# A change to a kernel

A Trainium2 kernel in raw Bass. Each change is traced through the code before it is run; then its result is given, and at the end why.

## The inputs

From the reference program:

~~~python
D_MODEL = 1024
BATCH = 1
SEQ = 256
DEPTH = 2
N_MIXERS = 2
HEAD_DIM = 64
MEM_LEN = 256
MEM_HEADS = 4
MEM_WIDTH = MEM_HEADS * HEAD_DIM
MIX_WIDTH = D_MODEL - MEM_WIDTH
CONV_WIDTH = 31
MOBA_HEADS = MIX_WIDTH // HEAD_DIM
MOBA_BLOCK = 256
MOBA_TOPK = 3
Q_CHUNK = 64
N_GROUPS = 4
EXPERTS_PER_GROUP = 8
EXPERT_TOPK = 2
D_EXPERT = 512
LN_EPS = 1e-5
DEEPNORM_ALPHA = (2 * DEPTH) ** 0.25
DEEPNORM_BETA = (8 * DEPTH) ** -0.25
N_CONV_LAYERS = (DEPTH + 1) // 2
N_MOBA_LAYERS = DEPTH // 2
ROPE_THETA = 10000.0
NORM_EPS = 1e-6
Q_BLOCK = 128
BIG = 1e9
NSA_HEADS = 8
NSA_KV_GROUPS = 2
NSA_HEADS_PER_GROUP = NSA_HEADS // NSA_KV_GROUPS
CMP_BLOCK = 32
CMP_STRIDE = 16
CMP_HIDDEN = 256
SLC_BLOCK = 64
SLC_TOPK = 16
WINDOW = 512
NSA_WIDTH = NSA_HEADS * HEAD_DIM
NSA_KV_WIDTH = NSA_KV_GROUPS * HEAD_DIM
DIFF_HEADS = 4
DIFF_QK_WIDTH = DIFF_HEADS * 2 * HEAD_DIM
DIFF_V_DIM = 2 * HEAD_DIM
DIFF_WIDTH = DIFF_HEADS * DIFF_V_DIM
SGU_CHUNK = 128
SGU_GROUPS = 4
SGU_WIDTH = 512
def setup_inputs(seed=0):
    out = dict(first_inputs(seed))
    for name, value in second_inputs(seed + 1).items():
        if name != "x":
            out[name + "_2"] = value
    return out
def setup_inputs(seed=0):
    import zlib
    import numpy as np
    out = dict(_drawn_inputs(seed))
    spreads = {}
    factors = {'conv_ln_g': 5.135,
     'conv_ln_b': 3.993,
     'b_rg': 7.473,
     'b_re': 5.455,
     'cmp_pos_k_2': 34.195,
     'cmp_pos_v_2': 3.013,
     'diff_lk1_2': 5.392,
     'diff_lk2_2': 22.432,
     'sgu_norm_2': 7.36,
     'b_merge_2': 8.0,
     'diff_subln_2': 2.715}
    for name, (base, spread) in spreads.items():
        noise = np.random.default_rng([zlib.crc32(name.encode()), seed]).standard_normal(out[name].shape)
        drawn = base * np.exp(spread * noise) if base else spread * noise
        out[name] = __import__('jax').numpy.asarray(drawn.astype(out[name].dtype))
    for name, factor in factors.items():
        out[name] = (out[name] * factor).astype(out[name].dtype)
    return out
~~~

## The kernel

This version passes the check below. Parts that the changes do not touch are left out, as marked.

~~~python
import math
import numpy as np
import concourse.bass as bass
from concourse import mybir
from collections import namedtuple
from contextlib import ExitStack
F = mybir.dt.float32
FR = mybir.dt.float32r
I32 = mybir.dt.int32
ACT = mybir.ActivationFunctionType
ALU = mybir.AluOpType
AX = mybir.AxisListType
# ... lines 13 to 46 left out
    at, cols = {}, []
    k = 0
    for name, a in c.items():
        at[name] = (k, a.shape[1])
# ... lines 51 to 54 left out
    def then_inc(self, sem, by=1):
        return self
# ... lines 57 to 61 left out
class Seq:
# ... lines 63 to 65 left out
    def put(self, *key):
        self.n += 1
        self.names[key] = self.n
        return 1
    def name(self, *key):
        self.names[key] = self.n
    def at(self, *key):
        return 0 if self.known is None else self.known[key]
    def has(self, *key):
        return self.known is not None and key in self.known
    def wait_ge(self, sem, value):
        if value > self.seen.get(id(sem), 0):
            self.e.wait_ge(sem, value)
            self.seen[id(sem)] = value
    def own(self, but=0):
        self.wait_ge(self.done, self.n - but)
# ... lines 82 to 84 left out
        self.before, slot.unit, self.freed, self.after = slot.unit, self, None, None
# ... lines 86 to 94 left out
class Piece:
    def __init__(self, k, unit, ap, hi, lo, before):
        self.k, self.unit, self.ap, self.before = k, unit, ap, before
        a, n = ap.shape[1], ap.shape[2]
        self.a = a
        self.hi, self.lo = (t[:, 0:a * n].rearrange("p (a n) -> p a n", a=a) for t in (hi, lo))
# ... lines 101 to 104 left out
        self.before, self.value, self.need, self.need_a, self.banks, self.turns = None, None, None, None, None, None
# ... lines 106 to 112 left out
def major(w, n0, n1):
    return w.rearrange("(p c) n -> p c n", p=128)[:, :, n0:n1]
def rows(w, n0, n1):
    return w.rearrange("(c p) n -> p c n", p=128)[:, :, n0:n1]
def two(a):
    return a.rearrange("p (t d) -> p t d", t=2)
def eights(a):
    return a[:, 0:2048].rearrange("p (c t) -> p c t", c=8)
def program(nc, I, out):
    const_at, const_np = constants()
    with ExitStack() as ctx:
        def sem(name):
            return ctx.enter_context(nc.semaphore(name))
        def sb(name, n, dt=F, of=ctx):
            return of.enter_context(nc.sbuf_tensor(name, [128, n], dt))
        def scope(*spec):
            with ExitStack() as s2:
                return [sb(name, n, dt, s2) for name, n, dt in spec]
        pe_done, act_done, dve_done, pool_done = (sem(x + "_done") for x in ("pe", "act", "dve", "pool"))
# ... lines 132 to 135 left out
        OVER = ("hot", "hotw", "rows", "rowsin", "g0in", "g0", "g1in", "g1", "u0in", "u0", "u1in", "u1", "silu", "gated",
                "turn", "turned", "d0in", "d0", "d1in", "d1", "y", "back", "added", "rolled", "next")
        over = {x: sem("over_" + x) for x in OVER}
        ring = [Slot(sb(f"ring{i}", UNIT)[:, :], sem(f"ring{i}_in"), sem(f"ring{i}_in2")) for i in range(4)]
        extra = [Slot(None, sem(f"extra{i}_in"), sem(f"extra{i}_in2")) for i in range(4)]
        X = two(sb("X", 2048)[:, :])
        CST = sb("CST", const_np.shape[1])
        EYE, MASK, UNSEEN = (sb(x, n, FR)[:, :] for x, n in (("EYE", 128), ("MASK", 128), ("UNSEEN", 64)))
        SM = sb("SM", 384)
        VT = sb("VT", 132)
        WR = sb("WR", 2 * 8 * 36)
        BR = sb("BR", 72)
        RB = sb("RB", 144)[:, :].rearrange("p (l k n) -> p l k n", l=2, k=2)
        GF = sb("GF", 32)[:, :].rearrange("p (l k c) -> p l k c", l=2, k=2)
        GN = sb("GN", 32)[:, :].rearrange("p (l k c) -> p l k c", l=2, k=2)
        W2 = sb("W2", 512)
        CS = sb("CS", 512)
        FLAG = sb("FLAG", 2, I32)
        NLAM = sb("NLAM", 2)[:, :]
        COS, SIN = CS[:, 0:256], CS[:, 256:512]
        ps = ctx.enter_context(nc.psum_tensor("ps", [128, 8, 512], F))
# ... lines 157 to 180 left out
        def cut(u, ap):
            pool = into["pool"]
            hi, lo, before = pool.pop(0)
            pieces.append(Piece(len(pieces), u, ap, hi, lo, before))
            pool.append((hi, lo, pieces[-1]))
            feeds[into["name"]][1] += 1
            u.freed = [(1, ("lo", pieces[-1].k))]
# ... lines 188 to 198 left out
        def wide(w, lo, hi):
            for n in range(lo, hi, 512):
                dense(major(w, n, min(n + 512, hi)), 8, min(512, hi - n))
        with ExitStack() as b1:
            GB, MK, MV = (sb(x, n, F, b1) for x, n in (("GB", 2048), ("MK", 1024), ("MV", 512)))
# ... lines 204 to 206 left out
            MIX, MOE = [], []
            for l in range(2):
                AR, XH, XL, YH, YL, *W = scope((f"ARm{l}", 11144, F), *[(f"{x}m{l}", 2048, FR) for x in ("XH", "XL", "YH", "YL")],
                                               *[(f"W{x}m{l}{i}", 2048, FR) for x in "HL" for i in range(2)])
                MIX.append((W, (eights(XH), eights(XL)), (YH, YL), AR))
# ... lines 212 to 221 left out
                            cut(u, u.ap[:, :, n:n + 256])
                    wide(w, 512, 768)
                    wide(w, 1280, 1536)
                else:
                    wide(I["moba_w_in"][0], 0, 2560)
                for n in range(0, 1024, 512):
                    dense(rows(I["w_o"][l], n, n + 512), 8, 512)
                t = scope((f"XHe{l}", 2048, FR), (f"XLe{l}", 2048, FR), (f"Ge{l}", 512, FR), (f"CTe{l}", 1024, FR),
                          (f"YHe{l}", 1024, FR), (f"YLe{l}", 1024, FR), (f"ARM{l}", 3464, F),
                          *[(f"rx{l}{i}", UNIT, F) for i in range(4)])
                for i, s in enumerate(extra):
                    s.ap, s.unit = t[7 + i][:, :], None
                k = turn[0] % 4
                slots = extra[:1] + ring[k:] + ring[:k] + extra[1:]
                MU = [[None] * 3 for _ in range(16)]
                order = [(pair, q) for pair in range(14) for q in range(3)]
                order += [(14, 0), (14, 1), (15, 0), (15, 1), (14, 2), (15, 2)]
                for n, (pair, q) in enumerate(order):
                    us = []
                    for x in range(2):
                        e = (l, (2 * pair + x) // 8, (2 * pair + x) % 8)
                        if q < 2:
                            src = major(I[("w_gate", "w_up")[q]][e], 0, 512), 8, 512
                        else:
                            src = I["w_down"][e].rearrange("(p c) n -> p c n", p=128), 4, 1024
                        u = Unit(*src, slots[0], 2 if n == 4 or n > 45 else 1)
                        if slots[0] in extra:
                            u.after = (l, extra.index(slots[0]))
                        slots.append(slots.pop(0))
                        u.freed = [(0, ("moe", l, pair, q, h)) for h in range(2)]
                        us.append(u)
                    loads.extend((u, h) for h in range(us[0].halves) for u in us)
                    MU[pair][q] = us
                _, XP = scope((f"over{l}", 5632, F), (f"XP{l}", 2048, F))
# ... lines 256 to 262 stand in the diff
        k = turn[0] % 4
        into["ring"], WORK = (ring[k:] + ring[:k])[0:3], (ring[k:] + ring[:k])[3].ap
        turn[0] = 0
        for l in range(2):
            with ExitStack() as m:
                O2 = [sb(f"{x}{l}", 3072, FR, m) for x in ("OH", "OL")]
                AB, = scope((f"AB{l}", 10752, F))
                MXH, MXL, AM = scope((f"MXH{l}", 2048, FR), (f"MXL{l}", 2048, FR), (f"AM{l}", 4608, F))
            FH, FL, AF = scope((f"FH{l}", 5632, FR), (f"FL{l}", 5632, FR), (f"AF{l}", 1536, F))
            B2.append((O2, AB, MXH, MXL, AM, FH, FL, AF))
            begin(f"in{l}", CV)
            w = I["w_in_2"][l]
            wide(w, 512, 768)
            wide(w, 0, 512)
            RAWS.append([])
            for k, n in enumerate(("cmp_k_w1_2", "cmp_v_w1_2")):
                u = unit(I[n][l].rearrange("(j p) n -> p j n", p=128), 16, 256)
                u.freed = [(0, ("cmp", l, k))]
                RAWS[l].append(u)
            wide(w, 1280, 1408)
            for lo, hi in ((768, 1280), (1304, 2840), (3352, 3864), (2840, 3352)):
                wide(w, lo, hi)
            for br in range(3):
                for h in range(2):
                    k = 1024 * br + 512 * h
                    wide(I["w_merge_2"][l], k, k + 512)
                    dense(rows(I["w_branch_%s_2" % "abc"[br]][l], 512 * h, 512 * h + 512), 4, 512)
            for n in range(0, 1024, 512):
                dense(rows(I["w_out_2"][l], n, n + 512), 8, 512)
            begin(f"ffn{l}", CV)
            for n in range(0, D_FF, 512):
                for w in ("w_ffn1_2", "w_ffn3_2"):
                    wide(I[w][l], n, min(n + 512, D_FF))
            w2 = rows(I["w_ffn2_2"][l], 0, 1024)
            for c0 in range(0, 22, 4):
# ... lines 298 to 303 left out
        def take(key, i=None):
            if i is None:
                spun[0] += 1
                i = spun[0] % 8
            last = held.get(i)
            if last is not None:
                assert a.known is None or a.has(*last) or v.has(*last), last
                if a.has(*last):
                    p.wait_ge(act_done, a.at(*last))
                if v.has(*last):
                    p.wait_ge(dve_done, v.at(*last))
            held[i], tile_in[key] = key, i
            return banks[i]
        def tile(*key):
            return banks[tile_in[key]]
# ... lines 319 to 327 left out
            while s.made < min(2 * (k + i + 1) + halves, 2 * (k + n)):
                split(pieces[s.made // 2], s.made % 2)
                s.made += 1
        def half(pc, q):
            h = pc.a // 2
            return slice(h, pc.a) if q else slice(0, h)
        def a_split(pc, q):
            cs = half(pc, q)
            landed(a, pc.unit, q)
            if pc.before:
                a.wait_ge(pe_done, p.at("piece", pc.before.k))
            a.e.activation(pc.hi[:, cs], pc.ap[:, cs], ACT.Copy).then_inc(act_done, a.put("hi", pc.k, q))
        def v_split(pc, q):
            cs = half(pc, q)
            v.wait_ge(act_done, a.at("hi", pc.k, q))
            v.e.tensor_tensor(pc.lo[:, cs], pc.ap[:, cs], pc.hi[:, cs].bitcast(F),
                              ALU.subtract).then_inc(dve_done, v.put("lo", pc.k, q))
            v.name("lo", pc.k)
        def a_next(feed, i, halves=2):
            ahead(a, a_split, feed, i, halves)
        def v_next(feed, i, halves=2):
            ahead(v, v_split, feed, i, halves)
        def p_piece(feed, i):
            return pieces[feeds[feed][0] + i]
        def p_half(pc, c):
            p.wait_ge(dve_done, v.at("lo", pc.k, 0 if c < pc.a // 2 else 1))
        def p_feat(key, pc, n0, src, nk=8, bank=None, ready=None):
            o = take(key, bank)[:, 0:256]
            for c in range(nk):
                p_half(pc, c)
                if ready:
                    p.wait_ge(dve_done, v.at(ready, c - c % 2))
                p.e.matmul(o, pc.hi[:, c, n0:n0 + 128], src[0][:, c, :], start=c == 0, stop=False)
                p.e.matmul(o, pc.hi[:, c, n0:n0 + 128], src[1][:, c, :], start=False, stop=False)
# ... lines 362 to 367 stand in the diff
                xh, xl = (s[:, c, t * 128:t * 128 + 128] for s in src)
                p_half(pc, c)
                if ready:
                    p.wait_ge(dve_done, v.at(*ready(c)))
                if between and c == cs[4]:
                    between()
                p.e.matmul(o, xh, pc.hi[:, c, :], start=first and c == cs[0], stop=False)
                p.e.matmul(o, xl, pc.hi[:, c, :], start=False, stop=False)
                m = p.e.matmul(o, xh, pc.lo[:, c, :], start=False, stop=last and c == cs[-1])
            m.then_inc(pe_done, p.put(*key))
            p.name("piece", pc.k)
        def p_transposed(tag, src, ready):
            for t in range(2):
                sv = src[:, t, :].rearrange("p (d c) -> p c d", c=8)
                ready(t)
                for c0 in (0, 4):
                    b = take((tag, t, c0))
                    for c in range(4):
                        m = p.e.transpose(b[:, c * 128:c * 128 + 128], sv[:, c0 + c, :], C("ident"))
                    m.then_inc(pe_done, p.put(tag, t, c0))
        def turned_part(dst, t, c0):
            return dst[:, c0:c0 + 4, 128 * t:128 * t + 128]
        def a_transposed(tag, dst):
            for t in range(2):
                for c0 in (0, 4):
                    pv = tile(tag, t, c0).rearrange("p (c t) -> p c t", c=4)
                    a.wait_ge(pe_done, p.at(tag, t, c0))
                    a.e.activation(turned_part(dst[0], t, c0), pv, ACT.Copy).then_inc(act_done, a.put("hi", tag, t, c0))
        def v_transposed(tag, dst):
            for t in range(2):
                for c0 in (0, 4):
                    pv = tile(tag, t, c0).rearrange("p (c t) -> p c t", c=4)
                    v.wait_ge(act_done, a.at("hi", tag, t, c0))
                    v.e.tensor_tensor(turned_part(dst[1], t, c0), pv, turned_part(dst[0], t, c0).bitcast(F),
                                      ALU.subtract).then_inc(dve_done, v.put(tag, t, c0))
# ... lines 403 to 409 left out
        def v_layer_norm(tag, t, gb, parts, src, between=None):
# ... lines 411 to 418 left out
            v.e.scalar_tensor_tensor(X[:, t, :], src[:, t, :], mv[:, 0:1], GB[:, 0, :], ALU.subtract,
# ... lines 420 to 432 left out
        def v_halves(hi, lo, x):
            v.e.tensor_copy(hi, x).then_inc(dve_done, v.put())
            v.own()
            return v.e.tensor_tensor(lo, x, hi.bitcast(F), ALU.subtract)
# ... lines 437 to 507 left out
        def a_turned(j):
            for t in range(2):
# ... lines 510 to 514 left out
                a.e.activation(j.PT[:, 0:j.heads, 0:nk, 128 * t:128 * t + 128], o,
                               ACT.Copy).then_inc(act_done, a.put("t", j.tag, t))
# ... lines 517 to 634 left out
        ms = tuple(eights(t) for t in MIX[0][2])
        def pe_memory():
# ... lines 637 to 644 left out
            for j in range(2):
                p_feat(("mk", j), pc, j * 128, ms)
# ... lines 647 to 658 left out
        def act_memory():
            a.wait_ge(cst_in, 16)
            a.e.activation(EYE, C("ident"), ACT.Copy).then_inc(act_done, a.put())
            a.e.activation(UNSEEN, C("madd"), ACT.Copy).then_inc(act_done, a.put())
            a.e.activation(MASK, C("before"), ACT.Copy, scale=NEG).then_inc(act_done, a.put("mask"))
# ... lines 664 to 667 left out
            for t in range(2):
                a.wait_ge(pe_done, p.at("mv", t))
                a.e.activation(MV[:, t, :], tile("mv", t)[:, 0:256], ACT.Copy).then_inc(act_done, a.put("mv", t))
# ... lines 671 to 721 left out
        def a_head_upper(j):
            a.wait_ge(pe_done, p.at("out", j.tag))
            a.e.activation(y_part(0, j.part)[0], tile("out", j.tag)[:, 0:256], ACT.Copy).then_inc(act_done, a.put("upper", j.tag))
        def v_head_lower(j):
            hi, lo = y_part(0, j.part)
            v.wait_ge(act_done, a.at("upper", j.tag))
            v.e.tensor_tensor(lo, tile("out", j.tag)[:, 0:256], hi.bitcast(F),
                              ALU.subtract).then_inc(dve_done, v.put("out", j.tag))
            v.name("y0", j.part)
        def v_head_out(l):
            def out(j):
                hi, lo = y_part(l, j.part)
                o = tile("out", j.tag)[:, 0:256]
                v.wait_ge(pe_done, p.at("out", j.tag))
                v_halves(hi, lo, o).then_inc(dve_done, v.put("out", j.tag))
# ... lines 737 to 760 left out
        def pe_conv():
            p.wait_ge(dve_done, v.at("x0", 1, 4))
            for s, n in enumerate(U_ORDER):
                pc = p_piece("mix0", 2 + s // 2)
                p_feat(("u", n), pc, (s % 2) * 128, MIX[0][1], bank=4 + s % 4)
# ... lines 766 to 797 left out
        def act_conv():
# ... lines 799 to 805 left out
            for s, n in enumerate(U_ORDER):
# ... lines 807 to 812 left out
                if n > 11:
                    a.wait_ge(pe_done, p.at("u", n))
                    a.e.activation(QM[0][:, n - 12, :], o, ACT.Copy, scale=SCALE).then_inc(act_done, a.put("u", n))
# ... lines 816 to 843 left out
            a_warm(ACT.Silu)
            for t in range(2):
                ts = slice(128 * t, 128 * t + 128)
                for j in range(6):
                    a.wait_ge(dve_done, v.at("normed", j // 2, t))
                    g_, b_ = VT[:, 6 + j:7 + j], VT[:, 12 + j:13 + j]
                    a.e.activation(SIL[:, j, ts], HC[:, j, ts], ACT.Silu, bias=b_,
                                   scale=g_).then_inc(act_done, a.put("conv out", j, t))
        def dve_conv():
# ... lines 853 to 866 left out
            def gated(j):
# ... lines 868 to 874 left out
            for s, n in enumerate(U_ORDER):
# ... lines 876 to 879 left out
                if 6 <= n < 12:
                    gated(n - 6)
# ... lines 882 to 897 left out
            for n, (k, j) in enumerate(taps_c):
# ... lines 899 to 902 left out
                if n == 10:
                    v.own(1)
                    v.e.tensor_tensor(HC[:, 0:2, :], HC[:, 0:2, :], bc_mid(M0, 2),
                                      ALU.subtract).then_inc(dve_done, v.put("c", 0))
# ... lines 907 to 912 left out
            v.e.tensor_tensor(HC[:, 2, :], HC[:, 2, :], M0, ALU.subtract).then_inc(dve_done, v.put("c", 2))
# ... lines 914 to 924 left out
            v.e.scalar_tensor_tensor(SD, tile("squares")[:, 0:256], 1.0 / 768, SD, ALU.mult,
                                     ALU.subtract).then_inc(dve_done, v.put("conv var"))
            v.name("squares")
            for t in range(2):
                ts = slice(128 * t, 128 * t + 128)
                v.e.tensor_tensor(HC[:, :, ts], HC[:, :, ts], bc_mid(MEAN[:, ts], 6), ALU.subtract).then_inc(dve_done, v.put())
# ... lines 931 to 936 left out
                for i in range(3):
                    hi, lo = (x[:, 512 * i:512 * i + 512].rearrange("p (j t) -> p j t", j=2)[:, :, ts] for x in MIX[0][2])
                    v.wait_ge(act_done, a.at("conv out", 2 * i + 1, t))
                    v_halves(hi, lo, SIL[:, 2 * i:2 * i + 2, ts]).then_inc(dve_done, v.put("y0", 2 * i, t))
                    v.name("y0", 2 * i + 1, t)
        def centred(j, x, ready):
            v.wait_ge(pe_done, ready)
            v.e.scalar_tensor_tensor(HC[:, j, :], x, VT[:, j:j + 1], M0, ALU.add, ALU.subtract).then_inc(dve_done, v.put("c", j))
# ... lines 945 to 955 left out
        def pe_moba():
# ... lines 957 to 960 left out
            for n in range(12):
                if n % 2 == 0:
                    pc = p_piece("mix1", n // 2)
                p_feat(("qk", n), pc, (n % 2) * 128, MIX[1][1])
# ... lines 965 to 969 left out
            for j in range(2):
                p_feat(("qm", j), pc, j * 128, MIX[1][1])
# ... lines 972 to 975 left out
        def act_moba():
# ... lines 977 to 982 left out
            for n in range(12):
                if n % 2 == 0:
                    a_next("mix1", n // 2)
                if n < 6:
                    a.wait_ge(pe_done, p.at("qk", n))
                    a.e.activation(MQ[:, n, :], tile("qk", n)[:, 0:256], ACT.Copy,
                                   scale=SCALE).then_inc(act_done, a.put("qk", n))
            for k in range(3):
                a_next("mix1", 6 + k)
                a.wait_ge(pe_done, p.at("v", k, 1))
                a.e.activation(MVV[:, 1, 256 * k:256 * k + 256], tile("v", k, 1)[:, 0:256],
                               ACT.Copy).then_inc(act_done, a.put("v", k, 1))
            a_next("mix1", 9)
            for j in range(2):
                a.wait_ge(pe_done, p.at("qm", j))
                a.e.activation(QM[1][:, j, :], tile("qm", j)[:, 0:256], ACT.Copy,
# ... lines 999 to 1027 left out
        def pe_out(l):
            ys = tuple(eights(t) for t in MIX[l][2])
# ... lines 1030 to 1057 left out
        def pe_logits(l, t):
            m = moes[l]
            b = take(("logits", l, t))
            for c in range(8):
                if c % 4 == 0:
                    p.wait_ge(act_done, a.at(f"xt{l}", t, c))
                i = p.e.matmul(b[0:36, 0:128], m.wr[:, c, :], m.XT[:, c, t * 128:t * 128 + 128], start=c == 0, stop=c == 7)
# ... lines 1065 to 1072 left out
        def act_raw(l, t):
            m, s = moes[l], small(f"sd{t}", 1)
            x = X[:, t, :]
            for c0 in (0, 4):
                a_plain(turned_part(m.XT, t, c0), tile(f"xt{l}", t, c0).rearrange("p (c t) -> p c t", c=4), f"xt{l}", t, c0)
# ... lines 1078 to 1084 left out
            a.e.activation(m.X[0][:, t, :], m.XP[t], ACT.Copy).then_inc(act_done, a.put("x halves", l, t))
# ... lines 1086 to 1123 left out
        def dve_lower(l, t):
            m = moes[l]
            v.wait_ge(act_done, a.at("x halves", l, t))
            v.e.tensor_tensor(m.X[1][:, t, :], m.XP[t], m.X[0][:, t, :].bitcast(F),
                              ALU.subtract).then_inc(dve_done, v.put("x halves", l, t))
# ... lines 1129 to 1137 left out
        for l in range(2):
# ... lines 1139 to 1149 left out
            m.XT = part(0, 2048).rearrange("p (c t) -> p c t", c=8)
            m.XG = part(0, 2048).rearrange("p (c s) -> p c s", c=8)
            m.J = part(0, 1024)
            m.H, m.HT = part(2048, 512), part(2560, 512).rearrange("p (c s) -> p c s", c=4)
# ... lines 1154 to 1193 left out
        def a_plain(dst, b, *key):
            a.wait_ge(pe_done, p.at(*key))
            a.e.activation(dst, b, ACT.Copy).then_inc(act_done, a.put(*key))
        def v_plain(dst, b, *key):
            v.wait_ge(pe_done, p.at(*key))
            v.e.tensor_copy(dst, b).then_inc(dve_done, v.put(*key))
# ... lines 1200 to 1206 left out
        def dve_route(l):
# ... lines 1208 to 1240 left out
            v.e.tensor_tensor(r.eg, lg, bc_end(r.gm, 4), ALU.subtract).then_inc(dve_done, v.put("eg", l))
# ... lines 1242 to 1247 left out
            v.e.tensor_tensor(r.m2, r.m2, r.m1, ALU.subtract).then_inc(dve_done, v.put("e2", l))
# ... lines 1249 to 1315 left out
        def dve_hot_weights(l, q):
# ... lines 1317 to 1320 left out
            v.e.tensor_tensor(m.GW.rearrange("p t (e s) -> p t e s", e=4),
                              m.G.bitcast(F).rearrange("p t (e s) -> p t e s", e=4),
# ... lines 1323 to 1365 left out
        def act_up(l, pair):
# ... lines 1367 to 1370 left out
            a.e.activation(m.H, tile("up", l, pair, 0), ACT.Silu).then_inc(act_done, a.put("up", l, pair, 0))
        def dve_up(l, pair):
# ... lines 1373 to 1375 left out
            v.e.tensor_tensor(m.H, m.H, tile("up", l, pair, 1), ALU.mult).then_inc(dve_done, v.put("up", l, pair, 1))
        def pe_turn(l, pair):
# ... lines 1378 to 1380 left out
            for c in range(4):
                i = p.e.transpose(b[:, c * 128:c * 128 + 128], m.H.rearrange("p (f c) -> p c f", c=4)[:, c, :], C("ident"))
# ... lines 1383 to 1428 left out
        def dve_down(l, pair, ns=(0, 1)):
            m = moes[l]
            for n in ns:
# ... lines 1432 to 1434 left out
                v.e.scalar_tensor_tensor(m.Y[1][:, k], tile("down", l, pair, n), weight(l, pair), m.Y[0][:, k].bitcast(F),
                                         ALU.mult, ALU.subtract).then_inc(dve_done, v.put("down", l, pair, n))
# ... lines 1437 to 1501 left out
        def dve_moe(l):
# ... lines 1503 to 1514 left out
            for t in range(2):
                v.wait_ge(act_done, a.at("scaled", l, t))
                v.e.scalar_tensor_tensor(X[:, t, :], X[:, t, :], small(f"mv{t}", 2)[:, 0:1], GB[:, 0, :], ALU.subtract,
# ... lines 1518 to 1575 left out
        def dve_angles():
# ... lines 1577 to 1579 left out
            v.e.tensor_tensor(NLAM, l4[:, :, 1], l4[:, :, 0], ALU.subtract).then_inc(dve_done, v.put())
# ... lines 1581 to 1639 left out
        def pe_over(l, some):
# ... lines 1641 to 1644 left out
            with e.If(some > 0):
                over_ready(e, l)
                for r in range(2):
                    with e.Fori(0, 32) as i:
                        step_in(p, "hotw")
                        for c in range(8):
                            for t in range(2):
                                for k in range(2):
                                    e.matmul(banks[c // 4][:, (c % 4) * 128:(c % 4) * 128 + 128],
                                             m.XC[k][:, t, c, :].bitcast(F), o.G[:, t, :], start=t == 0 and k == 0,
# ... lines 1655 to 1666 left out
                        step_in(p, "gated")
                        for c in range(4):
                            z = e.transpose(banks[5][:, c * 128:c * 128 + 128],
                                            m.H.rearrange("p (f c) -> p c f", c=4)[:, c, :], C("ident"))
# ... lines 1671 to 1685 left out
        def act_over(l, some):
# ... lines 1687 to 1692 left out
            with e.If(some > 0):
                over_ready(e, l)
                for r in range(2):
                    with e.Fori(0, 32) as i:
# ... lines 1697 to 1710 left out
                        e.activation(m.H, banks[3], ACT.Silu).then_inc(over["silu"], 1)
# ... lines 1712 to 1718 left out
        def dve_over(l, some):
# ... lines 1720 to 1727 left out
            with e.If(some > 0):
                over_ready(e, l)
                for r in range(2):
# ... lines 1731 to 1735 left out
                    with e.Fori(0, 32) as i:
# ... lines 1737 to 1749 left out
                        step_in(v, "silu")
                        e.tensor_tensor(m.H, m.H, banks[4], ALU.mult).then_inc(over["gated"], 1)
# ... lines 1752 to 1798 left out
        def a_folded(tag, l, k):
            for c0 in range(0, 8, 2):
                a.wait_ge(pe_done, p.at(tag, c0))
                for c in (c0, c0 + 1):
                    a.e.activation(XT[0][:, c, :], tile(tag, c0)[:, 256 * (c % 2):256 * (c % 2) + 256], ACT.Identity, bias=0.0,
                                   scale=GN[:, l, k, c:c + 1]).then_inc(act_done, a.put("hi", tag, c0))
        def v_folded(tag, l, k):
            for c0 in range(0, 8, 2):
                v.wait_ge(act_done, a.at("hi", tag, c0))
                for c in (c0, c0 + 1):
                    v.e.scalar_tensor_tensor(XT[1][:, c, :], tile(tag, c0)[:, 256 * (c % 2):256 * (c % 2) + 256],
                                             GN[:, l, k, c:c + 1], XT[0][:, c, :].bitcast(F), ALU.mult,
                                             ALU.subtract).then_inc(dve_done, v.put(tag, c0))
# ... lines 1812 to 1881 left out
        def o_parts(l, br):
            return tuple(t[:, 1024 * br:1024 * br + 1024].rearrange("p (c t) -> p c t", c=4) for t in B2[l][0])
        def p_rope(key, raw, i=None):
            n = raw.shape[1]
            p.e.matmul(take(key, i)[:, 0:n], C("perm"), raw, start=True, stop=True).then_inc(pe_done, p.put(*key))
        def v_rope(key, raw, dst, tmp, *name):
# ... lines 1888 to 1890 left out
            v.wait_ge(pe_done, p.at(*key))
            v.own()
            v.e.tensor_tensor(side(tmp), side(tile(*key)[:, 0:256 * n]), bc_mid(SIN, n),
                              ALU.mult).then_inc(dve_done, v.put(*key))
            v.e.tensor_tensor(side(dst), side(raw), bc_mid(COS, n), ALU.mult).then_inc(dve_done, v.put())
            v.own()
            v.e.tensor_tensor(dst, dst, tmp, ALU.add).then_inc(dve_done, v.put(*name))
        def twin(x, i):
            return x[:, 2 * i:2 * i + 2, :].rearrange("p j t -> p (j t)")
        N_NORM = ("begin", "ffn norm0")
        def pe_nsa(l):
            n, f = nsas[l], f"in{l}"
            def query(j):
                p_feat(("nq", l, j), p_piece(f, 1 + j // 2), (j % 2) * 128, XT)
# ... lines 1905 to 1913 left out
            for k in range(2):
                p_feat(("blocks", l, k), p_piece(f, 0), 128 * k, XT, ready=N_NORM[l])
# ... lines 1916 to 1923 left out
            p_feat(("gates", l), p_piece(f, 3), 0, XT)
            rope(1)
            pe_hidden_back(l, 1)
            p_feat(("keys", l, 0), p_piece(f, 4), 0, XT)
            pe_gates_back(l)
            pe_compressed_keys(l)
            p_feat(("vals", l, 0), p_piece(f, 4), 128, XT)
            keys_rope(0)
            pe_compressed_values(l)
            p_feat(("keys", l, 1), p_piece(f, 5), 0, XT)
# ... lines 1934 to 1936 left out
            p_feat(("vals", l, 1), p_piece(f, 5), 128, XT, bank=3)
# ... lines 1938 to 2029 left out
        def act_nsa(l):
            n, f = nsas[l], f"in{l}"
            def query(j):
                a.wait_ge(pe_done, p.at("nq", l, j))
                a.e.activation(n.QR[:, j, :], tile("nq", l, j)[:, 0:256], ACT.Copy,
                               scale=SCALE).then_inc(act_done, a.put("nq", l, j))
            def keys(k):
                a.wait_ge(pe_done, p.at("keys", l, k))
                a.e.activation(n.RAW[k], tile("keys", l, k)[:, 0:256], ACT.Copy).then_inc(act_done, a.put("keys", l, k))
            def hidden(k):
# ... lines 2040 to 2042 left out
                a.e.activation(n.HK, tile("hidden", l, k)[:, 0:256], ACT.Copy).then_inc(act_done, a.put("hidden", l, k))
            def vals(k):
                a.wait_ge(pe_done, p.at("vals", l, k))
                a.e.activation(n.VTT[k], tile("vals", l, k)[:, 0:256], ACT.Copy).then_inc(act_done, a.put("vals", l, k))
            def vals_back(k):
                a.wait_ge(pe_done, p.at("vals back", l, k))
                a.e.activation((n.VS, n.VW)[k], tile("vals back", l, k)[:, 0:256].rearrange("p (t d) -> p t d", t=2),
                               ACT.Copy).then_inc(act_done, a.put("vals back", l, k))
# ... lines 2051 to 2063 left out
            a.e.activation(n.GV[0:24, :], tile("gates", l)[0:24, 0:256], ACT.Copy).then_inc(act_done, a.put("gates", l))
# ... lines 2065 to 2075 left out
            for h in range(2):
                for r in range(4):
                    q0 = 32 * r
                    a.e.activation(n.VC[q0:q0 + 32, h, r // 2, (r % 2) * 64:(r % 2) * 64 + 64],
                                   tile("vc", l)[q0:q0 + 32, h * 64:h * 64 + 64],
                                   ACT.Copy).then_inc(act_done, a.put("vc", l))
# ... lines 2082 to 2103 left out
        def dve_nsa(l):
# ... lines 2105 to 2109 left out
            ended(v, *(("ffn", 0) if l else ("moe", 1)))
# ... lines 2111 to 2133 left out
            def out(j):
                if j.br == 2:
                    hi, lo = o_part(l, 0, j.j)
                    v.wait_ge(pe_done, p.at("no", l, j.j))
                    v_halves(hi, lo, tile("no", l, j.j)[:, 0:256]).then_inc(dve_done, v.put("no", l, j.j))
                elif j.j == 0:
                    v.wait_ge(pe_done, p.at("pc", l))
                    v.e.tensor_copy(n.PT, tile("pc", l).rearrange("p (g t) -> p g t", g=2)).then_inc(dve_done, v.put("pc", l))
            v_attend(n.jobs, out, lambda i: dve_diff_in(l, i), True)
        def dve_rows(l):
# ... lines 2144 to 2149 left out
            v.e.tensor_tensor(P, b, bc_end(most, 32), ALU.subtract).then_inc(dve_done, v.put("rows", l))
# ... lines 2151 to 2181 left out
        def a_blocks(l, k):
            a.wait_ge(pe_done, p.at("blocks", l, k))
            for to, x in blocks(l, k):
                a.e.activation(to, x, ACT.Copy).then_inc(act_done, a.put("blocks", l, k))
# ... lines 2186 to 2193 left out
        def a_keys(l, k, K):
# ... lines 2195 to 2197 left out
            for h in range(2):
                r = slice(64 * h, 64 * h + 64)
                a.e.activation(K[r, h, h, :], n.TMP2[r, :], ACT.Copy).then_inc(act_done, a.put("keys in", l, k))
        def pool_nsa(l):
            n = nsas[l]
            ended(g, *(("ffn", 0) if l else ("moe", 1)))
# ... lines 2204 to 2230 left out
        def pe_diff_in(l, i):
# ... lines 2232 to 2235 left out
            if i < 8:
                p_feat(("dqk", l, i), p_piece(f, DIFF + i // 2), (i % 2) * 128, XT, bank=B_FILL)
            else:
                pe_diff_values(l, 0)
        def pe_diff_values(l, k):
            for t in range(2):
                p_toks(("dv", l, k, t), p_piece(f"in{l}", DIFF + 4 + k), t, XT, bank=B_FILL + t)
        def act_diff_in(l, i):
            d, f = diffs[l], f"in{l}"
            if i < 8:
# ... lines 2246 to 2248 left out
                a.e.activation(d.RAW[i % 2], tile("dqk", l, i)[:, 0:256], ACT.Copy,
# ... lines 2250 to 2322 left out
        def pe_sgu_in(l, i):
# ... lines 2324 to 2326 left out
            for x in range(2):
                if 0 < i < 3:
                    p_toks(("sv", l, i - 1, x), p_piece(f, SGU + i - 1), x, XT, bank=B_FILL + x)
                elif i > 2:
                    p_feat(("su", l, 2 * (i - 3) + x), p_piece(f, SGU + i - 1), 128 * x, XT, bank=B_FILL + x)
# ... lines 2332 to 2371 left out
        def pe_gated(l, k):
            s = sgus[l]
            b = take(("gated", l, k))
# ... lines 2375 to 2378 left out
            i.then_inc(pe_done, p.put("gated", l, k))
        def dve_gated(l, k):
            s = sgus[l]
            S = s.S2[:, (k % 2) * 256:(k % 2) * 256 + 256]
            hi, lo = o_part(l, 2, k)
            v.wait_ge(pe_done, p.at("gated", l, k))
            v.own()
            v.e.tensor_tensor(S.rearrange("p (n t) -> p n t", n=2),
                              tile("gated", l, k)[:, 0:256].rearrange("p (n t) -> p n t", n=2),
                              bc_mid(s.BS.rearrange("p (g t) -> p g t", g=4)[:, k, :], 2),
                              ALU.add).then_inc(dve_done, v.put("gated", l, k))
# ... lines 2390 to 2393 left out
            v_halves(hi, lo, S).then_inc(dve_done, v.put("o2", l, k))
# ... lines 2395 to 2443 left out
        def dve_difference(l, k):
            d = diffs[l]
            q = slice(256 * k, 256 * k + 256)
            hi, lo = o_part(l, 1, k)
# ... lines 2448 to 2452 left out
            v_halves(hi, lo, d.R[:, q]).then_inc(dve_done, v.put("o1", l, k))
# ... lines 2454 to 2456 left out
        for l in range(2):
            m = Merge()
            _, _, MXH, MXL, AM, *_ = B2[l]
            m.hi, m.lo = MXH, MXL
            m.MX = AM[:, 0:2048].rearrange("p (c t) -> p c t", c=8)
            m.SG = WORK[:, 1024:3072].rearrange("p (s k t) -> p s k t", s=2, k=4)
# ... lines 2463 to 2466 left out
        def pe_merge(l):
            f = f"in{l}"
            for n in range(6):
                br, hf = n // 2, n % 2
                for j in range(4):
                    if j % 2 == 0:
                        pc = p_piece(f, PIECE[n][j // 2])
                    p_feat(("mg", l, n, j), pc, (j % 2) * 128, XT)
# ... lines 2475 to 2481 left out
                for j in range(4):
                    if j == 0:
                        o_ready(l, br)
                    p_feat(("mb", l, n, j), pc, j * 128, o_parts(l, br), nk=4)
# ... lines 2486 to 2488 left out
            ms_ = tuple(eights(t) for t in (m.hi, m.lo))
# ... lines 2490 to 2495 left out
            for t in range(2):
                p_folded(f"merge norm{l}", t)
            p.name("end", "merge", l)
        PIECE = [[SGU + 4 + 3 * n + q for q in range(3)] for n in range(6)] + [[SGU + 22 + n for n in range(4)]]
        def act_merge(l):
            m, f = merges[l], f"in{l}"
            for n in range(6):
                br, hf, i = n // 2, n % 2, n % 2
                for j in range(4):
# ... lines 2505 to 2514 left out
                    a.e.activation(m.SG[:, i, j, :], tile("mg", l, n, j)[:, 0:256], ACT.Sigmoid,
# ... lines 2516 to 2522 left out
            a_layer_norm(f"merge norm{l}", 0)
            a_next(f"ffn{l}", -1)
            a_layer_norm(f"merge norm{l}", 1)
            a.name("end", "merge", l)
        def dve_merge(l):
# ... lines 2528 to 2532 left out
            for n in range(6):
# ... lines 2534 to 2542 left out
                for j in range(4):
# ... lines 2544 to 2547 left out
                    if br == 0:
                        v.e.tensor_tensor(m.MX[:, c, :], b, m.SG[:, i, j, :],
                                          ALU.mult).then_inc(dve_done, v.put("mb", l, n, j))
                    else:
# ... lines 2552 to 2554 left out
                        v.e.tensor_tensor(m.MB[:, q, :], b, m.SG[:, i, j, :],
# ... lines 2556 to 2571 left out
            for n, t in WO_ORDER:
# ... lines 2573 to 2580 left out
                if n == 3:
                    v_rms(f"merge norm{l}", t, 4)
                    v_scale(f"merge norm{l}", t)
                if (n, t) == (2, 1):
                    v_next(f"ffn{l}", -1)
            v.name("end", "merge", l)
        def dve_mixed(l, c):
            m = merges[l]
            k = slice(256 * c, 256 * c + 256)
            v.wait_ge(pool_done, g.at("mixed", l, 4 + c // 4, c % 4))
            v_halves(m.hi[:, k], m.lo[:, k], m.MX[:, c, :]).then_inc(dve_done, v.put(f"mixed{l}", c))
        def pool_merge(l):
            m = merges[l]
            for n in range(2, 6):
                for j in range(4):
                    c, q = 4 * (n % 2) + j, j % 2
                    g.wait_ge(dve_done, v.at("mb", l, n, j))
                    g.own()
                    g.e.tensor_tensor(m.MX[:, c, :], m.MX[:, c, :], m.MB[:, q, :],
                                      ALU.add).then_inc(pool_done, g.put("mixed", l, n, j))
        class Ffn:
            pass
        ffns = []
        for l in range(2):
            w = Ffn()
            w.H = tuple(t[:, :].rearrange("p (c t) -> p c t", t=256) for t in B2[l][5:7])
            w.SG = B2[l][7][:, 0:1024].rearrange("p (k t) -> p k t", k=4)
            w.FV = B2[l][7][:, 1024:1536].rearrange("p (k t) -> p k t", k=2)
            ffns.append(w)
        W_DOWN = 4 * 5 + 2
        def pe_ffn(l):
            f, w = f"ffn{l}", ffns[l]
            i = 0
            for n, m in enumerate(HALVES):
                for q in ("fg", "fu"):
                    for h in range(m):
# ... lines 2617 to 2623 stand in the diff
                for c in range(2):
                    hi, lo = (x[:, 2 * i + c, t * 128:t * 128 + 128] for x in w.H)
                    wh, wl = (x[:, c, n * 512:n * 512 + 512] for x in (pc.hi, pc.lo))
                    p_half(pc, c)
                    p.wait_ge(dve_done, v.at("fh", l, 2 * i + c))
                    p.e.matmul(bs[t, n], hi, wh, start=i + c == 0, stop=False)
                    p.e.matmul(bs[t, n], lo, wh, start=False, stop=False)
                    m = p.e.matmul(bs[t, n], hi, wl, start=False, stop=i == 10 and c == 1)
                m.then_inc(pe_done, p.put("fd", l, t, n))
                p.name("piece", pc.k)
            for i in range(9):
                for t in range(2):
                    for n in range(2):
                        down(i, t, n)
            for t in range(2):
                for i, n in ((9, 0), (9, 1), (10, 0), (10, 1)) if t == 0 else ((9, 0), (10, 0), (9, 1), (10, 1)):
                    down(i, t, n)
            if l == 0:
                for t in range(2):
                    p_folded("ffn norm0", t)
            p.name("end", "ffn", l)
        def act_ffn(l):
            f, w = f"ffn{l}", ffns[l]
            if l:
                a.e.dma_start(NG1, I["final_norm_2"].partition_broadcast(128)).then_inc(gain_in, 16)
            a_folded(f"merge norm{l}", l, 1)
            i = c = 0
            for n, m in enumerate(HALVES):
# ... lines 2652 to 2671 stand in the diff
            for t in range(2):
                a_layer_norm(f"ffn norm{l}", t)
# ... lines 2674 to 2679 stand in the diff
            i = c = 0
            for n, m in enumerate(HALVES):
# ... lines 2682 to 2703 stand in the diff
                for n in range(2):
                    xs = X[:, t, n * 512:n * 512 + 512]
                    v.wait_ge(pe_done, p.at("fd", l, t, n))
                    v.own()
                    v.e.tensor_tensor(xs, xs, tile("fd", l, t, n), ALU.add).then_inc(dve_done, v.put("fd", l, t, n))
                    v_stats("stats", t, n, 2, xs)
                v_rms(f"ffn norm{l}", t, 2)
                if l == 0:
                    v_scale("ffn norm0", t)
                else:
                    dve_final(t)
# ... lines 2715 to 2720 stand in the diff
            v.e.reciprocal(r, r).then_inc(dve_done, v.put())
            v.wait_ge(gain_in, 16)
            v.own()
            v.e.scalar_tensor_tensor(X[:, t, :], X[:, t, :], r, NG1, ALU.mult, ALU.mult).then_inc(dve_done, v.put("final", t))
        def pe_all():
            pe_memory()
            pe_conv()
            pe_out(0)
            pe_moe(0)
            pe_moba()
            pe_out(1)
            pe_moe(1)
            for l in range(2):
                pe_nsa(l)
                pe_diff(l)
                pe_merge(l)
                pe_ffn(l)
        def act_gb(l):
            a.wait_ge(dve_done, v.at("tokens", l))
            landed(a, moes[l].units[15][2][1], 1)
            load_gb(I["ln2_g"][l], I["ln2_b"][l])
        def act_all():
            a_first_loads()
            act_memory()
            act_conv()
            act_out(0)
            act_moe(0)
            act_moba()
            act_out(1)
            act_moe(1)
            act_begin()
            for l in range(2):
                act_nsa(l)
                act_diff(l)
# ... lines 2755 to 2782 left out
        def sp_all():
            after = {(l, i): (f"wo{l}", 3, 1) if i else (("u", 11), ("qm", 1))[l] for l in range(2) for i in range(4)}
            for k, (u, h) in enumerate(loads):
                y_first_loads(k)
                part = u.parts[h]
                if u.before:
                    ends = u.before.freed
                    for engine, key in ends if u.halves == 1 else [ends[min(h, len(ends) - 1)]]:
                        if engine:
                            y.wait_ge(dve_done, v.at(*key))
                        else:
                            y.wait_ge(pe_done, p.at(*key))
# ... lines 2795 to 2841 left out
def kernel(**inputs):
# ... lines 2843 to 2850 left out
    out = nc.dram_tensor("out_x", (1, T, D), F, kind="ExternalOutput").ap()
# ... lines 2852 to 2854 left out
~~~

## The check

Each version is built for the chip and then run in the instruction-level simulator with its race detector on. The run must end, and the outputs must be finite and agree with the reference within bounds. A version can fail by a data race, a semaphore race, a deadlock, NaN or inf, wrong values, a read of memory that it has not written, or a refusal by the build. The simulator fills memory that was never written with NaN and refuses most reads of bytes that still belong to an earlier tile.

## Change 1, to the kernel above

~~~diff
--- before.py
+++ after.py
@@ -256,7 +256,8 @@
                 MOE.append((t, MU, two(XP[:, :])))
         CV = [sb(f"C{x}{i}", 2048, FR) for x in "HL" for i in range(2)]
         CV = [(CV[i], CV[2 + i], None) for i in range(2)]
-        XT = tuple(eights(sb(k, 2048, FR)) for k in ("XTH", "XTL"))
+        XTHL = sb("XTHL", 4096, FR)[:, :].rearrange("p (c t) -> p c t", c=8)
+        XT = XTHL[:, :, 0:256], XTHL[:, :, 256:512]
         NG1 = sb("NG1", 1024)[:, :]
         DR = sb("DR", 256)[:, :].rearrange("p (t m) -> p t m", t=2)
         B2, RAWS = [], []
@@ -362,6 +363,25 @@
                 m = p.e.matmul(o, pc.lo[:, c, n0:n0 + 128], src[0][:, c, :], start=False, stop=c == nk - 1)
             m.then_inc(pe_done, p.put(*key))
             p.name("piece", pc.k)
+        def p_wide(key, pc, n0, ready):
+            b = take(key)
+            for c in range(8):
+                p_half(pc, c)
+                p.wait_ge(dve_done, v.at(ready, c - c % 2))
+                if c:
+                    p.e.matmul(b[:, 0:256], pc.lo[:, c, n0:n0 + 128], XT[0][:, c, :], start=False, stop=False)
+                m = p.e.matmul(b, pc.hi[:, c, n0:n0 + 128], XTHL[:, c, :], start=c == 0, stop=c == 7)
+                if c == 0:
+                    p.e.matmul(b[:, 0:256], pc.lo[:, c, n0:n0 + 128], XT[0][:, c, :], start=False, stop=False)
+            m.then_inc(pe_done, p.put(*key))
+            p.name("piece", pc.k)
+        def a_second(dst, *key):
+            a.wait_ge(pe_done, p.at(*key))
+            a.e.activation(dst, tile(*key)[:, 256:512], ACT.Copy).then_inc(act_done, a.put(*key))
+        def v_joined(dst, *key):
+            v.wait_ge(act_done, a.at(*key))
+            v.own()
+            v.e.tensor_tensor(dst, tile(*key)[:, 0:256], dst, ALU.add).then_inc(dve_done, v.put(*key))
         def p_toks(key, pc, t, src, cs=range(8), ready=None, bank=None, between=None, first=True, last=True):
             o = (take(key, bank) if first else tile(*key))[:, 0:256]
             for c in cs:
@@ -2617,7 +2637,7 @@
                         pc = p_piece(f, i)
                         i += 1
                         for j in range(2):
-                            p_feat((q, l, n, 2 * h + j), pc, j * 128, XT, ready=f"merge norm{l}")
+                            p_wide((q, l, n, 2 * h + j), pc, j * 128, f"merge norm{l}")
             bs = {(t, n): take(("fd", l, t, n)) for t in range(2) for n in range(2)}
             def down(i, t, n):
                 pc = p_piece(f, W_DOWN + i)
@@ -2652,20 +2672,25 @@
                 for h in range(m):
                     a_next(f, i)
                     i += 1
-                    for j in range(2):
-                        k = 2 * h + j
-                        a.wait_ge(pe_done, p.at("fg", l, n, k))
+                    for k in (2 * h, 2 * h + 1):
                         if n:
-                            a.wait_ge(dve_done, v.at("ffn gated", l, n - 1))
-                        a.e.activation(w.SG[:, k, :], tile("fg", l, n, k)[:, 0:256],
-                                       ACT.Silu).then_inc(act_done, a.put("fg", l, n, k))
+                            a.wait_ge(dve_done, v.at("gated", l, c - 1))
+                        a_second(w.SG[:, k, :], "fg", l, n, k)
+                    if h:
+                        act_silu(l, n, 0)
                 for h in range(m):
                     a_next(f, i)
                     i += 1
-                    for j in range(2):
-                        a.wait_ge(dve_done, v.at("fu", l, n, 2 * h + j))
-                        a.e.activation(w.H[0][:, c, :], w.FV[:, c % 2, :], ACT.Copy).then_inc(act_done, a.put("fh", l, c))
+                    if h == 0:
+                        act_silu(l, n, m - 1)
+                    for k in (2 * h, 2 * h + 1):
+                        if c > 1:
+                            a.wait_ge(dve_done, v.at("fh", l, c - 2))
+                        a_second(w.FV[:, c % 2, :], "fu", l, n, k)
+                        if c:
+                            act_rounded(l, c - 1)
                         c += 1
+            act_rounded(l, 21)
             a_warm(ACT.Sqrt)
             for c0 in range(0, 22, 2):
                 a_next(f, W_DOWN + c0 // 2)
@@ -2674,6 +2699,15 @@
             if l == 0:
                 a_next("in1", -1)
             a.name("end", "ffn", l)
+        def act_silu(l, n, h):
+            w = ffns[l]
+            for k in (2 * h, 2 * h + 1):
+                a.wait_ge(dve_done, v.at("fg", l, n, k))
+                a.e.activation(w.SG[:, k, :], w.SG[:, k, :], ACT.Silu).then_inc(act_done, a.put("silu", l, n, k))
+        def act_rounded(l, c):
+            w = ffns[l]
+            a.wait_ge(dve_done, v.at("gated", l, c))
+            a.e.activation(w.H[0][:, c, :], w.FV[:, c % 2, :], ACT.Copy).then_inc(act_done, a.put("fh", l, c))
         def dve_ffn(l):
             f, w = f"ffn{l}", ffns[l]
             v_folded(f"merge norm{l}", l, 1)
@@ -2682,22 +2716,21 @@
                 for h in range(m):
                     v_next(f, i)
                     i += 1
+                    for k in (2 * h, 2 * h + 1):
+                        v_joined(w.SG[:, k, :], "fg", l, n, k)
                 for h in range(m):
                     v_next(f, i)
                     i += 1
-                    for j in range(2):
-                        k = 2 * h + j
-                        v.wait_ge(act_done, a.at("fg", l, n, k))
-                        v.wait_ge(pe_done, p.at("fu", l, n, k))
+                    for k in (2 * h, 2 * h + 1):
+                        fv = w.FV[:, c % 2, :]
+                        v_joined(fv, "fu", l, n, k)
+                        v.wait_ge(act_done, a.at("silu", l, n, k))
                         v.own()
-                        v.e.tensor_tensor(w.FV[:, c % 2, :], tile("fu", l, n, k)[:, 0:256], w.SG[:, k, :],
-                                          ALU.mult).then_inc(dve_done, v.put("fu", l, n, k))
-                        v.wait_ge(act_done, a.at("fh", l, c))
-                        v.own()
-                        v.e.tensor_tensor(w.H[1][:, c, :], w.FV[:, c % 2, :], w.H[0][:, c, :].bitcast(F),
-                                          ALU.subtract).then_inc(dve_done, v.put("fh", l, c))
+                        v.e.tensor_tensor(fv, fv, w.SG[:, k, :], ALU.mult).then_inc(dve_done, v.put("gated", l, c))
+                        if c:
+                            dve_rest(l, c - 1)
                         c += 1
-                v.name("ffn gated", l, n)
+            dve_rest(l, 21)
             for c0 in range(0, 22, 2):
                 v_next(f, W_DOWN + c0 // 2)
             for t in range(2):
@@ -2715,6 +2748,11 @@
             v.name("end", "ffn", l)
             if l == 0:
                 v_next("in1", -1)
+        def dve_rest(l, c):
+            w = ffns[l]
+            v.wait_ge(act_done, a.at("fh", l, c))
+            v.e.tensor_tensor(w.H[1][:, c, :], w.FV[:, c % 2, :], w.H[0][:, c, :].bitcast(F),
+                              ALU.subtract).then_inc(dve_done, v.put("fh", l, c))
         def dve_final(t):
             r = small(f"sd{t}", 1)
             v.wait_ge(act_done, a.at("sd", "ffn norm1", t))
~~~

### Trace

1. Hunks, in order.
   - XT becomes two column halves of one tensor XTHL, [128, 8, 512].
   - Helpers `p_wide`, `a_second` and `v_joined` are added. PE fills a whole 512-column bank, ACT takes columns 256:512, DVE adds columns 0:256.
   - `pe_ffn` calls `p_wide`.
   - `act_ffn` copies second halves into SG and FV, applies Silu in place, and rounds one chunk late.
   - `act_silu` and `act_rounded` are added.
   - `dve_ffn` joins, multiplies under the name `("gated", l, c)`, and subtracts one chunk late through `dve_rest`, also added. The name "ffn gated" disappears.

2. XTHL. Bytes per partition are 4096*4 = 16384, the same as two tensors of 2048 floats, so space does not grow. `XT[0][:, c, :]` is 256 contiguous columns at 512c, and XT[1] lies at 512c+256. `a_folded` and `v_folded` index by c, so they still write what `p_wide` reads. The moving operand is 512 columns and the output is 512 fp32, one bank exactly. Users of XT in left-out lines cannot be checked.

3. `p_wide` sums. At c=0 the wide matmul comes first with start=True, so it clears the bank's bits and overwrites all 512 columns; the narrow lo matmul then accumulates on 0:256. At c=1..7 the narrow one comes first and the wide one second. At c=7 the wide one carries stop=True and is the last issued, so `m.then_inc` sits on the final matmul. The first half holds hi*XH + lo*XH and the second half holds hi*XL. Their sum matches the three products of `p_feat`. Only one group is open in the bank, so the Trainium skill's rule about a start clearing another group's bits is respected.

4. Do ACT and DVE collide in one bank? `a_second` waits for pe_done. `v_joined` does `v.wait_ge(act_done, a.at(*key))` before reading the bank, so the two reads are ordered. For reuse, `take` waits on both engines when both have the key; both put ("fg", ...) and ("fu", ...). No collision arises here.

5. SG through a block with m=2. ACT writes SG[k], DVE joins after `v.own()`, `act_silu` waits for the DVE "fg" name, and the multiply waits for "silu". In the next block, ACT's write of SG waits for `("gated", l, c - 1)`, with c at 4, 8, ..., 20, which is the previous block's last multiply. With m=2, groups 0 and 1 get Silu once each. With m=1, h=0 is covered by `act_silu(l, n, m - 1)` alone. SG is closed locally.

6. FV and the delayed steps.
   - c=0: ACT writes FV[0], DVE joins and multiplies.
   - c=1: ACT writes FV[1] and rounds 0; DVE joins and multiplies 1, then `dve_rest(0)`.
   - c=2: ACT's write of FV[0] waits for DVE "fh" 0, which `dve_rest(0)` has given.
   - Boundary c=3 to 4: ACT rounds 2, waits for gated 3, and does the new fg copies. DVE does rest 2, then joins them. Nothing is circular.
   - Last: rounded 21 and rest 21 follow the loops.

   `dve_rest` has no own wait, but its ACT "fh" wait follows ACT's wait on gated c, which orders the multiply's write. Local order holds.

7. Splitting ahead: does `a_next(f, i)` wait for something ACT has not released? With two CV buffers, piece i+1 needs piece i-1 finished, and ACT has already taken both of its outputs. No cycle there.

8. New names: is each key unique within its engine's table? "silu" and the ACT "fg" and "fu" keys meet no printed rival. `v.put("gated", l, c)` in `dve_ffn` has c=0..21. `dve_gated(l, k)` already contains `v.put("gated", l, k)`, under the same engine object v and the same tuple shape. Its k goes through the SGU groups (`[:, k, :]` of a g=4 view), so k=0..3. Keys ("gated", l, 0) to ("gated", l, 3) therefore occur twice per layer. The replaced code used "ffn gated", a different first word.

9. What does the table do with a repeated key? `put` does `self.names[key] = self.n` without a check, so the later value wins. `at` returns `self.known[key]`, or 0 when known is None, so values come from an earlier complete recording. That is also how PE can ask for DVE counts of work traced later. The lines that fill `known` are left out, but `at` and `has` admit that reading. In program order `pe_all` runs nsa, diff, merge, ffn, and the merge consumes the SGU output "o2", so `dve_gated` precedes `dve_ffn` for the layer. The known value of ("gated", 0, 0) is then the FFN multiply's count, far above the SGU addition's.

10. Who waits on the SGU name before the FFN? `pe_gated` does `b = take(("gated", l, k))`, leaving held[bank] = ("gated", l, k). The next taker of that bank runs `if v.has(*last): p.wait_ge(dve_done, v.at(*last))`. The "mg" and "mb" calls of `pe_merge` alone make 6*(4+4) = 48 default-bank takes over eight banks, so each such bank is retaken there at the latest. PE in layer 0 then waits for dve_done to reach the count of an FFN multiply.

11. Can that count be reached? The FFN multiply for c=0 follows `v_joined` on "fu", which waits for ACT `a_second`, which waits for PE's `p_wide` of "fu". PE reaches that only after the merge, where it is already blocked. DVE likewise stalls for merge products "mb". No other engine increments dve_done in the printed code. The cycle is PE on DVE on ACT on PE, independent of timing.

12. Weighing. The arithmetic, bank handover, SG and FV reuse all close. The duplicated DVE key makes PE wait in layer 0, before any FFN output exists, for work that depends on PE itself. It is certain on every schedule and met before any wrong value could reach the output. The forecast is a deadlock.

Verdict before the run: it deadlocks (chance of passing: 4 in 100).

### Result

The version deadlocked.

~~~text
DeadlockException: Deadlock detected!
simulate(): machine quiescent with 42 timeline(s) still parked — deadlock:
  core 0 I-13472: parked on SemWait { wait: SyncWait { sync_type: semaphore, id: 100, ant_name: Some("pe_done"), wait_mode: sem_ge_imm, wait_value: Some(1023), wait_reg: None }, receive_overhead_ns: 8 }
  core 0 I-17228: parked on SemWait { wait: SyncWait { sync_type: semaphore, id: 100, ant_name: Some("pe_done"), wait_mode: sem_ge_imm, wait_value: Some(1019), wait_reg: None }, receive_overhead_ns: 11 }
  core 0 I-18981: parked on SemWait { wait: SyncWait { sync_type: semaphore, id: 102, ant_name: Some("dve_done"), wait_mode: sem_ge_imm, wait_value: Some(1162), wait_reg: None }, receive_overhead_ns: 8 }
  core 0 I-19549: parked on SemWait { wait: SyncWait { sync_type: semaphore, id: 102, ant_name: Some("dve_done"), wait_mode: sem_ge_imm, wait_value: Some(1175), wait_reg: None }, receive_overhead_ns: 0 }
  core 0 I-7075: parked on SemWait { wait: SyncWait { sync_type: semaphore, id: 102, ant_name: Some("dve_done"), wait_mode: sem_ge_imm, wait_value: Some(1263), wait_reg: None }, receive_overhead_ns: 29 }
[cut]
~~~

## Trying a fix

Steps 8 to 11 found this: both `dve_gated` and `dve_ffn` put ("gated", l, 0..3). Among the parked dve_done waits for 1162, 1175 and 1263, one is likely the retake PE cannot pass; the message names no engines. A distinct first word at the put and both its FFN readers suffices.

~~~diff
--- before.py
+++ after.py
@@ -2675,5 +2675,5 @@
                     for k in (2 * h, 2 * h + 1):
                         if n:
-                            a.wait_ge(dve_done, v.at("gated", l, c - 1))
+                            a.wait_ge(dve_done, v.at("ffn gated", l, c - 1))
                         a_second(w.SG[:, k, :], "fg", l, n, k)
                     if h:
@@ -2707,5 +2707,5 @@
         def act_rounded(l, c):
             w = ffns[l]
-            a.wait_ge(dve_done, v.at("gated", l, c))
+            a.wait_ge(dve_done, v.at("ffn gated", l, c))
             a.e.activation(w.H[0][:, c, :], w.FV[:, c % 2, :], ACT.Copy).then_inc(act_done, a.put("fh", l, c))
         def dve_ffn(l):
@@ -2727,5 +2727,5 @@
                         v.wait_ge(act_done, a.at("silu", l, n, k))
                         v.own()
-                        v.e.tensor_tensor(fv, fv, w.SG[:, k, :], ALU.mult).then_inc(dve_done, v.put("gated", l, c))
+                        v.e.tensor_tensor(fv, fv, w.SG[:, k, :], ALU.mult).then_inc(dve_done, v.put("ffn gated", l, c))
                         if c:
                             dve_rest(l, c - 1)
~~~

With ("ffn gated", l, c) the bank retake waits for the SGU addition again, while the block boundary and `act_rounded` still wait for the FFN multiply. No instruction or count moves, and space is unchanged. The FV and SG waits close when followed by chunk. What remains is a second fault that the deadlock hid: a left-out user of XT or of a renamed key, or a race in the new FFN order. That risk looks small. Chance of passing: 88 in 100.

The patched version passed the check.

The run confirms that the deadlock is gone and that no second fault lay behind it in the simulator; the patched version was not run on a chip. The patch cures the fault: the SGU addition gets its own count back, and the FFN multiply keeps the count that it had. It adds no order and gives up no overlap and no part of the change. The three hunks were tested only together. No printed line shows another place to mend.

## Why change 1 failed

The deciding rule comes from the code. `put` does `self.names[key] = self.n`, so when later work on the same engine puts the same name, a wait meant for the earlier work takes the later count. It deadlocks where the later work depends on what the waiting engine issues after that wait, as here. Before the change the FFN used ("fu", l, n, k) and "ffn gated", which kept the SGU counts intact. The semaphore waits are part of the program, so a chip would hang too (not run).

The trace in hindsight. The forecast was right. Step 8 decided it by finding the second writer of ("gated", l, k); steps 9 to 11 turned it into a cycle. Recounted, these hold: 6*(4+4) = 48 "mg" and "mb" takes, 16384 bytes for XTHL, and block starts c = 4, 8, ..., 20 from `W_DOWN = 4 * 5 + 2`. Step 9 rested on left-out lines for how `known` is filled, and step 8 inferred k = 0..3 from the view. The patched version keeps `p_wide`, the SG and FV handovers and the delayed rounding, so its pass agrees with steps 3 to 6, on the simulator only.

To carry over. When a change adds or renames a key in a shared last-write-wins table of semaphore counts, search every other `put` and `name` on that engine for the same tuple, and check which earlier waits, including those in bank reuse, would pick up the later count.
